# A change to a kernel

A Trainium2 kernel in raw Bass. Each change is traced through the code before it is run; then its result is given, and at the end why.

## The inputs

From the reference program:

~~~python
D_MODEL = 1024
BATCH = 1
SEQ = 512
DEPTH = 1
GRID_W = 64
CTX_LEN = 256
D_MIX = D_MODEL
C_CONV = D_MIX // 2
CONV_K = 31
N_HEADS = 8
QK_NOPE = 64
QK_ROPE = 32
V_DIM = 64
Q_LORA = 384
KV_LORA = 256
D_FF = 2816
FFN_K = 3
Q_BLOCK = 128
ROPE_THETA = 10000.0
LN_EPS = 1e-5
ALPHA = (2 * DEPTH) ** 0.25
BETA = (8 * DEPTH) ** -0.25
D_IN = 2 * C_CONV + Q_LORA + KV_LORA + QK_ROPE
SOFTMAX_SCALE = (QK_NOPE + QK_ROPE) ** -0.5
F32 = jnp.float32
RMS_EPS = 1e-6
N_ATTN_HEADS = 8
ATTN_HEAD_DIM = 64
ATTN_W = N_ATTN_HEADS * ATTN_HEAD_DIM
IDX_HEADS = 16
IDX_DIM = 32
IDX_Q = IDX_HEADS * IDX_DIM
TOPK_MAX = 256
Q_BLOCK_2 = 64
N_BUCKETS = 32
MAX_DISTANCE = 128
RWKV_HEADS = 8
RWKV_HEAD = 64
RWKV_W = RWKV_HEADS * RWKV_HEAD
DECAY_LORA = 64
ICLR_LORA = 64
GATE_LORA = 128
RWKV_IN = 3 * RWKV_W + DECAY_LORA + ICLR_LORA + GATE_LORA
GN_EPS = 64e-5
RWKV_START = 3 * ATTN_W + IDX_Q + IDX_DIM + IDX_HEADS
N_IN = RWKV_START + RWKV_IN + 2 * D_MODEL
N_EXPERTS = 64
N_GROUPS = 8
def setup_inputs(seed=0):
    out = dict(first_inputs(seed))
    for name, value in second_inputs(seed + 1).items():
        if name != "x":
            out[name + "_2"] = value
    return out
def setup_inputs(seed=0):
    import zlib
    import numpy as np
    out = dict(_drawn_inputs(seed))
    spreads = {}
    factors = {'conv_dw_b': 3.715,
     'conv_ln_b': 4.115,
     'q_norm_g': 5.28,
     'kv_norm_g': 3.186,
     'norm1_g_2': 3.768,
     'k_k_2': 64.0,
     'k_a_2': 5.123,
     'lnx_g_2': 36.528,
     'lnx_b_2': 44.16,
     'final_g_2': 7.494,
     'conv_ln_g': 2.814,
     'rel_bias_2': 5.876,
     'decay_up_2': 4.434,
     'norm2_g_2': 8.0,
     'router_bias_2': 7.524}
    for name, (base, spread) in spreads.items():
        noise = np.random.default_rng([zlib.crc32(name.encode()), seed]).standard_normal(out[name].shape)
        drawn = base * np.exp(spread * noise) if base else spread * noise
        out[name] = jnp.asarray(drawn.astype(out[name].dtype))
    for name, factor in factors.items():
        out[name] = (out[name] * factor).astype(out[name].dtype)
    return out
~~~

## The kernel

This version passes the check below. Parts that the changes do not touch are left out, as marked.

~~~python
from contextlib import ExitStack
import numpy as np
import concourse.bass as bass
from concourse import mybir
F32 = mybir.dt.float32
I32 = mybir.dt.int32
U32 = mybir.dt.uint32
ALU = mybir.AluOpType
ACT = mybir.ActivationFunctionType
AX = mybir.AxisListType
P = 128
D = 1024
KD = D // P
T = 512
# ... lines 15 to 24 left out
D_FF = 2816
NF = D_FF // P
# ... lines 27 to 29 left out
WS_COLS = 4096
# ... lines 31 to 35 left out
    at = 0
# ... lines 37 to 50 left out
        self.sem, self.n = ctx.enter_context(nc.semaphore(name)), 0
    def by(self, instruction, step=1):
        instruction.then_inc(self.sem, step)
        self.n += step
        return self.n
def link(engine, instruction, signal):
    engine.wait_ge(signal.sem, signal.by(instruction))
class Program:
    pass
class Memory:
    def __init__(self, tensor, size):
        self.tensor, self.free, self.place = tensor, [(0, size)], {}
    def buffer(self, name, shape):
        n = -(-int(np.prod(shape[1:])) // 8) * 8
        for i, (at, size) in enumerate(self.free):
# ... lines 66 to 77 left out
    def release(self, *names):
        for name in names:
            at, n, _ = self.place[name]
            self.free.append((at, n))
        merged = []
        for at, n in sorted(x for x in self.free if x[1]):
            if merged and merged[-1][0] + merged[-1][1] == at:
                merged[-1] = (merged[-1][0], merged[-1][1] + n)
            else:
                merged.append((at, n))
        self.free = merged
def setup(nc, ctx, dram):
    K = Program()
    K.dram = dram
    arena = ctx.enter_context(nc.sbuf_tensor("arena", [P, ARENA], F32))
    K.memory = Memory(arena, ARENA)
    K.dma_signal = lambda name: Signal(nc, ctx, name)
    sb = K.buffer = K.memory.buffer
    K.flag = lambda name: Signal(nc, ctx, name)
    K.ident = sb("ident", [P, P])
    K.ones = sb("ones", [P, P])
    K.cols = sb("cols", [P, NCOLS])
    K.ws = sb("ws", [P, 2, WS_COLS])
    K.mod = sb("mod", [P, MOD, 2])
    K.fold = sb("fold", [P, 8, KD])
    K.res = sb("res", [P, NT, D])
    K.row = sb("row", [P, 4, D])
    K.stats = sb("stats", [P, 6, 2, 6])
    K.mv = sb("mv", [P, 6, 2])
    K.rstd = sb("rstd", [P, 6])
    K.psum = ctx.enter_context(nc.psum_tensor("psum", [P, 8 * 512], F32))
    K.bank = [K.psum[:, 512 * i:512 * i + 512] for i in range(8)]
    K.ws_landed = [K.flag(f"ws_landed{i}") for i in range(2)]
    K.ws_issued = 0
    K.ws_freed = []
    K.ws_taken = 0
    K.act_step = K.flag("act_step")
    K.dve_step = K.flag("dve_step")
    K.pool_step = K.flag("pool_step")
    K.rows_landed = K.flag("rows_landed")
    return K
def new_signals(nc, K, owner, ctx):
    sems = K.own
    if sems:
        with nc.Block() as block:
            @block.gpsimd
            def _(pool):
                nums = sorted(x.sem.num for x in sems)
                first = nums[0]
                for a, b in zip(nums, nums[1:] + [None]):
                    if b != a + 1:
                        pool.sem_clear(range(first, a + 1))
                        first = b
        owner.close()
    K.own = []
    K.ws_freed = [None] * len(K.ws_freed)
# ... lines 134 to 136 left out
    K.flag = signal
def col(K, name, i=0, n=1):
# ... lines 139 to 145 left out
def stream_loop(K, sp, tiles, count, used):
    base = K.ws_issued
    stream(K, sp, tiles[0])
    stream(K, sp, tiles[1])
    with sp.Fori(1, count // 2) as i:
        for s in range(2):
            sp.wait_ge(used, i * 2 + (s - 1))
            src = tiles[bass.ds(i * 2 + s, 1)].rearrange("a p n -> (a p) n")
            sp.dma_start(K.ws[:, (base + s) % 2, 0:src.shape[1]], src).then_inc(K.ws_landed[(base + s) % 2].sem, 16)
# ... lines 155 to 157 left out
def take(K, pe):
    n = K.ws_taken
    pe.wait_ge(K.ws_landed[n % 2].sem, 16 * (n // 2 + 1))
    K.ws_taken += 1
    return K.ws[:, n % 2, :]
def take_in_loop(K, pe, i, s):
    n = K.ws_taken + s
    pe.wait_ge(K.ws_landed[n % 2].sem, i * 16 + 16 * (n // 2 + 1))
    return K.ws[:, n % 2, :]
def free(K, signal, value=None):
    K.ws_freed.append((signal.sem, signal.n if value is None else value))
# ... lines 169 to 171 left out
    for half in range(2):
        link(dve, dve.bn_stats(K.stats[:, j, half, :], src[:, 512 * half:512 * half + 512]), step)
    link(dve, dve.bn_aggr(K.mv[:, j, :], K.stats[:, j, :, :].rearrange("p a b -> p (a b)")), step)
ADA_TILES = 12
# ... lines 176 to 183 left out
        last = pe.matmul(out[:, 2 * (4 * n + c):2 * (4 * n + c) + 2], rows[:, P * c:P * c + P], sel, start=True, stop=True)
    return last
def phase_modulate(nc, K, ctx):
    d, sb = K.dram, K.buffer
    K.h1 = K.buffer("h1", [P, KD, KEYS])
    K.stage = sb("ada_w_stage", [P, 4, WS_COLS])
    K.part = sb("ada_part", [P, 2, 512])
    cx = sb("cx", [P, NCT, D])
    K.vec, K.vec2, K.sel = sb("ada_vec", [P, KD, 32]), sb("ada_vec2", [P, KD, 32]), sb("ada_sel", [P, 2])
    K.sel_rows = sb("ada_sel_rows", [P, P])
    small = K.flag("small_landed")
    xin = [K.flag(f"x_landed{j}") for j in range(NT + NCT)]
    K.ada_in = [K.flag(f"ada_landed{i}") for i in range(4)]
    used, copied = K.ada_used, K.ada_copied = K.flag("ada_used"), K.flag("ada_copied")
    zeroed, silu, sel_done = K.flag("ada_vec_zeroed"), K.flag("silu_c_done"), K.flag("ada_sel_done")
    summed = K.ada_columns_done = K.flag("ada_columns_done")
# ... lines 200 to 203 left out
    moved = [K.flag("h1_by_act"), K.flag("h1_by_dve")]
# ... lines 205 to 207 left out
    with nc.Block() as block:
        @block.tensor
        def _(pe):
            def turn(n):
                k, part = n // 2, n % 2
                if n >= 5:
                    pe.wait_ge(moved[(n - 5) % 2].sem, (n - 5) // 2 + 1)
# ... lines 215 to 218 left out
            pe.wait_ge(silu.sem, 1)
# ... lines 220 to 258 left out
        def _(act):
# ... lines 260 to 266 left out
            def copy(i):
                act.wait_ge(used.sem, i + 1)
                if i >= 2:
                    act.wait_ge(summed.sem, i - 1)
                copied.by(act.activation(K.part[:, i % 2, :], K.bank[i % 2], ACT.Copy))
            def move(n):
                act.wait_ge(turned.sem, n + 1)
                moved[0].by(act.activation(K.h1[:, n // 2, 0:CTX], ring(n)[:, 0:CTX], ACT.Identity,
                                           bias=K.mod[:, SH1 + n // 2, 1:2], scale=K.mod[:, SC1 + n // 2, 1:2]))
# ... lines 276 to 293 left out
        def _(dve):
# ... lines 295 to 306 left out
            for half in range(2):
                ks = slice(4 * half, 4 * half + 4)
                two = lambda ap: ap.rearrange("p (s k) -> p s k", s=2)[:, :, ks]
                dve.wait_ge(summed.sem, 2 * half + 2)
# ... lines 311 to 317 left out
class Taps:
    def __init__(self, K):
        self.K, self.conv = K, K.row[:, 2:4, :].rearrange("p a n -> p (a n)").rearrange("p (k t) -> p k t", k=4)
        self.next, self.last, self.left = [0] * 4, [None] * 4, 4 * CONV_K
    def more(self, dve, count, blocks):
        K, conv = self.K, self.conv
        for _ in range(min(count, self.left)):
# ... lines 325 to 335 left out
def phase_project(nc, K, ctx):
    d = K.dram
    sb = K.buffer
    K.vpad = sb("vpad", [P, 4, T + 2 * PAD])
    K.cq = sb("cq", [P, KQ, T])
    K.ckv = sb("ckv", [P, KKV, KEYS])
    K.kr = sb("kr", [P, KEYS])
    K.rope = sb("rope", [P, 2, T])
# ... lines 344 to 351 left out
    used, copied, summed = K.ada_used, K.ada_copied, K.ada_columns_done
    sum_bank = K.bank[7][:, 0:2 * MOD].rearrange("p (m v) -> p m v", v=2)
    K.tap = K.flag("conv_tap")
    K.taps = Taps(K)
# ... lines 356 to 363 left out
    with nc.Block() as block:
# ... lines 365 to 434 left out
        def _(act):
            def ada(n):
                if n < ADA_TILES:
                    act.wait_ge(used.sem, n + 1)
                    if n >= 6:
                        act.wait_ge(summed.sem, n - 1)
# ... lines 441 to 471 left out
        def _(dve):
# ... lines 473 to 480 left out
            dve.wait_ge(summed.sem, ADA_TILES)
# ... lines 482 to 505 left out
def phase_mix(nc, K, ctx):
    d = K.dram
    sb = K.buffer
    K.cat = sb("cat", [P, KD, T])
# ... lines 510 to 516 left out
    conv = K.taps.conv
    sig = K.flag
# ... lines 519 to 530 left out
        for lo, size in ((0, CTX), (CTX, T)):
# ... lines 532 to 540 left out
    S = [K.psum[:, 1024 * i:1024 * i + KEYS] for i in range(2)]
    PT = K.psum[:, 2048:2048 + KEYS]
    MEAN = 19
    with nc.Block() as block:
# ... lines 545 to 659 left out
        def _(pool):
            link(pool, pool.memset(qT[:, :, :], 0.0), q_zero)
            for h in range(HEADS):
                rows = low if h % 2 else high
# ... lines 664 to 673 left out
        def _(dve):
# ... lines 675 to 686 left out
            for t in range(2):
# ... lines 688 to 690 left out
                for r, h in enumerate((1, 3, 0, 2)):
                    rows = slice(32 * r, 32 * r + 32)
# ... lines 693 to 700 left out
            for n in range(UNITS + 1):
# ... lines 702 to 709 left out
                if MEAN + 2 <= n < MEAN + 4:
                    for k in (0, 1) if n == MEAN + 2 else (2, 3):
                        cent.by(dve.tensor_tensor(conv[:, k, :], conv[:, k, :], rs[:, :], ALU.subtract))
# ... lines 713 to 719 left out
                if MEAN + 10 <= n < MEAN + 12:
                    for k in (0, 1) if n == MEAN + 10 else (2, 3):
                        nrm.by(dve.tensor_tensor(conv[:, k, :], conv[:, k, :], rs[:, :], ALU.mult))
    K.memory.release("sq", "rs", "qr", "qs", "q_heads", "k_heads", "v", "probT", "nmax", "rsum", "vpad", "cq", "ckv", "kr", "rope")
EARLY = T // 2
def project_tokens(K, pe, lhs, tiles, per, mm, after):
    slots = [take(K, pe).rearrange("p (k n) -> p k n", k=per) for _ in range(tiles)]
    for t in range(NT):
        for half in range(2):
# ... lines 729 to 732 left out
        if t == NT - 1:
            for _ in range(tiles):
                free(K, mm)
# ... lines 736 to 740 left out
def turn_rows(K, pe, src, t, ready, turned):
    pe.wait_ge(ready.sem, t + 1)
    for k in range(KD):
        last = pe.transpose(K.psum[:, D * t + P * k:D * t + P * k + P], src[:, t, P * k:P * k + P], K.ident[:, :])
    turned.by(last)
def move_rows(K, act, t, add, mul, turned, moved):
    act.wait_ge(turned.sem, t + 1)
# ... lines 748 to 763 stand in the diff
            stream(K, sp, d["w_up"][1])
        @block.vector
        def _(dve):
            for t in range(NT):
                dve.wait_ge(mm.sem, t + 1)
                link(dve, dve.tensor_tensor(gated[:, :], K.psum[:, D * t:D * t + D], K.row[:, 0, :], ALU.mult), K.dve_step)
                link(dve, dve.tensor_tensor(K.res[:, t, :], K.res[:, t, :], gated[:, :], ALU.add), K.dve_step)
                norm_stats(K, dve, K.res[:, t, :], t, K.dve_step)
                link(dve, dve.tensor_scalar(K.rstd[:, t:t + 1], K.mv[:, t, 1:2], LN_EPS, None, ALU.add), var)
# ... lines 773 to 778 stand in the diff
                act.wait_ge(var.sem, t + 1)
                root.by(act.activation(K.rstd[:, t:t + 1], K.rstd[:, t:t + 1], ACT.Sqrt))
                if t:
                    move_rows(K, act, t - 1, 1, 0, turned, moved)
            move_rows(K, act, NT - 1, 1, 0, turned, moved)
# ... lines 784 to 796 stand in the diff
    col_bank = K.bank[7][:, 0:32].rearrange("p (m v) -> p m v", v=2)
    FIRST = 4
    with nc.Block() as block:
        @block.tensor
        def _(pe):
            def ada_end(j):
                pe.wait_ge(a2copy.sem, j + 1)
                if j < 4:
                    a2cols.by(ada_columns(pe, K.bank[7], K.part[:, j % 2, :], K.sel[:, :], j))
                else:
# ... lines 807 to 821 stand in the diff
                        pe.wait_ge(a2out.sem, 1)
                    ada_end(j - 1)
                if 0 <= j < ADA_TILES:
                    pe.wait_ge(a2in[j % 2].sem, 16 * (j // 2 + 1))
                    pe.wait_ge(a2copy.sem, j)
                    a2mm.by(ada_products(pe, K.bank[6], aw[:, j % 2, :], K.vec2))
        @block.sync
        def _(sp):
            par.by(sp.dma_start(taps[:, :, :], d["ffn_taps"].rearrange("p (n t) -> p n t", t=8)), 16)
            for n in range(2, NF):
                stream(K, sp, d["w_up"][n])
            stream(K, sp, d["w_down"][0])
            stream(K, sp, d["w_down"][1])
        @block.scalar
# ... lines 836 to 851 stand in the diff
                        act.wait_ge(a2cols.sem, j - 1)
# ... lines 853 to 874 stand in the diff
                    link(dve, dve.tensor_tensor(K.fold[:, 2, :], col_bank[:, KD:2 * KD, 0], col(K, "ada_b_2", KD, KD), ALU.add), K.dve_step)
                    link(dve, dve.tensor_scalar(K.fold[:, 2, :], K.fold[:, 2, :], 1.0, None, ALU.add), K.dve_step)
                    link(dve, dve.tensor_tensor(K.fold[:, 2, :], K.fold[:, 2, :], col(K, "norm1_g_2", 0, KD), ALU.mult), a2out)
# ... lines 878 to 888 stand in the diff
        @block.gpsimd
        def _(pool):
            def ada(j):
                if j >= 2:
                    pool.wait_ge(a2mm.sem, j - 1)
                a2in[j % 2].by(pool.dma_start(aw[:, j % 2, :], d["ada_w_2"][j]), 16)
            ada(0)
            ada(1)
            a2bias.by(pool.dma_start(K.arow[:, :, :].rearrange("p a n -> p (a n)"), d["ada_b_2"].rearrange("a b n -> (a b n)")[2 * D:6 * D].partition_broadcast(P)), 16)
            pool.wait_ge(K.gates_out.sem, 16)
            spread(K, pool, 0, d["gate_rows"][0, KD:2 * KD, :].rearrange("k p -> (k p)"))
            for slot, name in ((1, "b_down"), (2, "ln1_g"), (3, "ln1_b")):
                spread(K, pool, slot, d["rows"][ROWS.index(name)])
            pool.wait_ge(K.rows_landed.sem, K.rows_landed.n)
            r = [K.row[:, i, :] for i in range(4)]
# ... lines 904 to 906 left out
            link(pool, pool.tensor_scalar(r[2], r[2], ALPHA, 0.0, ALU.mult, ALU.add), K.pool_step)
            for t in range(NT):
                link(pool, pool.tensor_tensor(K.res[:, t, :], K.res[:, t, :], r[2], ALU.mult), K.pool_step)
                link(pool, pool.tensor_tensor(K.res[:, t, :], K.res[:, t, :], r[3], ALU.add), K.pool_step)
            for j in range(2, ADA_TILES):
# ... lines 912 to 918 stand in the diff
    mm, var, root, normed = sig("down_summed"), sig("var_2"), sig("root_2"), sig("normed_2")
    taken = sig("down_tile_used")
    squared, ms, root2, scaled = sig("x_squared"), sig("ms_2"), sig("root_rms"), sig("x_scaled")
    turned, moved = sig("turned_2"), sig("h_written_2")
    per = 4
    spare, early_in = sb("w_down_early", [P, per * D + (NF - 5 * per) * D]), sig("w_down_early_landed")
    spilled = K.dma_signal("mod_rows_in_dram")
    early = {2: spare[:, 0:per * D].rearrange("p (k n) -> p k n", n=D), 5: spare[:, per * D:].rearrange("p (k n) -> p k n", n=D)}
    with nc.Block() as block:
        @block.tensor
        def _(pe):
            def products(t, n, w, first=False, last=False):
                inner = range(per * n, min(per * n + per, NF))
                for half in range(2):
                    for k in inner:
                        out = pe.matmul(K.bank[2 * t + half], K.hmid[:, k, P * t:P * t + P], w[:, k % per, 512 * half:512 * half + 512],
                                        start=(first and k == inner[0]), stop=(last and k == inner[-1]))
                return out
            for n in range(2):
                w = take(K, pe).rearrange("p (k n) -> p k n", k=per)
                for t in range(NT):
                    last = products(t, n, w, first=(n == 0))
                taken.by(last)
                free(K, taken)
            pe.wait_ge(early_in.sem, 32)
            late = {}
            for t in range(NT):
                order = (3, 4, 2, 5) if t == NT - 1 else (2, 5, 3, 4)
                for n in order:
                    if t == 0 and n in (3, 4):
                        late[n] = take(K, pe).rearrange("p (k n) -> p k n", k=per)
                    last = products(t, n, late[n] if n in (3, 4) else early[n], last=(n == order[-1]))
                    if t == NT - 1 and n in (3, 4):
                        taken.by(last)
                        free(K, taken)
# ... lines 954 to 956 left out
            def in_ahead(blocks):
                pe.wait_ge(moved.sem, 2 * KD)
                at = K.ws_taken
                pe.wait_ge(K.ws_landed[at % 2].sem, 16 * (at // 2 + 1))
# ... lines 961 to 1012 left out
    K.rows_expected = K.rows_landed.n
# ... lines 1014 to 1017 left out
def phase_in2(nc, K, ctx):
    d, sb, sig = K.dram, K.buffer, K.flag
    K.sga = sb("gates_a", [P, KD, T])
    K.z = sb("z2", [P, NZ, T])
    K.gw = sb("gate_w", [P, 2, KD * P])
    K.gw_in = [sig("gate_w_landed0"), sig("gate_w_landed1")]
    K.v2 = sb("v2", [P, NT, T])
    K.toe = sb("toe", [P, HEADS, T])
    relb, hot, line = sb("relb", [33, HEADS]), sb("hot", [33, TOE]), sb("toe_line", [HEADS, TOE])
    summed, act_out, dve_out = sig("z_summed"), sig("z_out_act"), sig("z_out_dve")
    v_mm, v_out = sig("v2_summed"), sig("v2_out")
    rel_ms, rel_in, toe_mm, toe_sb, toe_dma = sig("relb_set"), K.dma_signal("relb_landed"), sig("toe_summed"), sig("toe_copied"), K.dma_signal("toe_moved")
    K.toe_dma = toe_dma
    filled = sig("expert_out_filled")
    with nc.Block() as block:
        @block.tensor
        def _(pe):
            for s in range(2):
                w = take_in_loop(K, pe, 0, s).rearrange("p (k m) -> p k m", k=KD)
                rest = slice(0 if s else EARLY, T)
                for b in range(4):
# ... lines 1039 to 1041 left out
                    last.then_inc(summed.sem, 1)
            with pe.Fori(1, 3) as i:
                for s in range(2):
                    w = take_in_loop(K, pe, i, s).rearrange("p (k m) -> p k m", k=KD)
                    for b in range(4):
# ... lines 1047 to 1049 left out
                        last.then_inc(summed.sem, 1)
            summed.n += 24
            K.ws_taken += 6
            for n in range(6):
                K.ws_freed.append((summed.sem, 4 * n + 4))
# ... lines 1055 to 1074 left out
        def _(sp):
# ... lines 1076 to 1080 left out
            base = K.ws_issued
            for n in range(4):
                sp.wait_ge(summed.sem, 4 * n + 4)
# ... lines 1084 to 1093 left out
        def _(act):
            act.sem_inc(act_out.sem, 4)
            with act.Fori(0, 3) as i:
                for n in range(4):
                    act.wait_ge(summed.sem, i * 8 + (2 * n + 1))
                    act.activation(K.z[:, bass.ds(i * 8 + 2 * n, 1), :].rearrange("p a t -> p (a t)"), K.bank[2 * n], ACT.Copy).then_inc(act_out.sem, 1)
            for b in (0, 2):
                act.wait_ge(summed.sem, 24 + b + 1)
                act.activation(K.z[:, 24 + b, :], K.bank[b], ACT.Copy).then_inc(act_out.sem, 1)
# ... lines 1103 to 1110 left out
        def _(dve):
            dve.sem_inc(dve_out.sem, 4)
            with dve.Fori(0, 3) as i:
                for n in range(4):
                    dve.wait_ge(summed.sem, i * 8 + (2 * n + 2))
                    dve.tensor_copy(K.z[:, bass.ds(i * 8 + (2 * n + 1), 1), :].rearrange("p a t -> p (a t)"), K.bank[2 * n + 1]).then_inc(dve_out.sem, 1)
            for b in (1, 3):
                dve.wait_ge(summed.sem, 24 + b + 1)
# ... lines 1119 to 1130 left out
TOPK, IDX_HEADS, IDX_DIM = min(256, T // 4), 16, 32
NEG, TAKEN = -3.0e38, -3.3e38
ATT_SCALE = 64 ** -0.5
def phase_sparse(nc, K, ctx):
    d, sb, sig = K.dram, K.buffer, K.flag
    K.att2 = sb("att2", [P, 4, T])
# ... lines 1137 to 1158 left out
    with nc.Block() as block:
        @block.tensor
        def _(pe):
# ... lines 1162 to 1164 left out
            def index_dots(m):
# ... lines 1166 to 1168 left out
                for j in range(2):
                    rows = slice(a + IDX_DIM * j, a + IDX_DIM * j + IDX_DIM)
# ... lines 1171 to 1351 left out
def phase_recur(nc, K, ctx):
    d, sb, sig = K.dram, K.buffer, K.flag
    s = sig
    row = K.row[:, :, :].rearrange("p a n -> p (a n)")
# ... lines 1356 to 1363 left out
    t1, t2, starts, xw = tile(3), tile(4), tile(6), tile(7)
    norm_bank = [K.bank[b] for b in (3, 4, 0, 1)]
    gr = row.rearrange("p (m t) -> p m t", m=KD)
    gr_mm, gr_sb, gr_out, K.attn_in = s("gate_r_summed"), s("gate_r_out"), K.dma_signal("gate_r_in_dram"), K.dma_signal("attn_branch_landed")
# ... lines 1368 to 1555 left out
    first_mm, first_out, corner_mm, corner_out, joined_mm, joined_out = (s(n) for n in ("first_turned", "first_turned_out", "corner", "corner_out", "joined", "joined_out"))
# ... lines 1557 to 1575 left out
    with nc.Block() as block:
        @block.tensor
        def _(pe):
            def mixed(c, g):
                for q in range(2):
                    for h in range(2):
                        rows = slice(64 * h, 64 * h + 64)
# ... lines 1583 to 1585 left out
            def small(h, q, bank, at, left, i, right, j):
                rows, out = slice(64 * h, 64 * h + 64), slice(64 * i, 64 * i + 64)
                return pe.matmul(K.bank[bank + h][out, at + 64 * q:at + 64 * q + 64], left[rows, q, 0, now.start + 64 * i:now.start + 64 * i + 64],
                                 right[rows, q, 0, now.start + 64 * j:now.start + 64 * j + 64], start=True, stop=True)
            for c in range(NCH):
# ... lines 1591 to 1604 left out
                for q in range(4):
                    for h in range(2):
                        rows = slice(64 * h, 64 * h + 64)
# ... lines 1608 to 1670 left out
                pe.wait_ge(first_out.sem, c + 1)
# ... lines 1672 to 1697 left out
        def _(act):
            for c in range(NCH):
# ... lines 1700 to 1711 left out
                act.wait_ge(first_mm.sem, c + 1)
# ... lines 1713 to 1730 left out
        def _(dve):
            dve.wait_ge(gr_out.sem, gr_out.n)
            dve.wait_ge(masks_halved.sem, 8)
            for c in range(NCH):
# ... lines 1735 to 1747 left out
                def mixed(g):
# ... lines 1749 to 1786 left out
def phase_branches(nc, K, ctx):
    d, sb, sig = K.dram, K.buffer, K.flag
    sga, arow = K.sga, K.row
# ... lines 1790 to 1792 left out
    sq, gated = sb("sq_gn", [P, 4, T]), sb("gated3", [P, D])
    K.h2 = sb("h2", [P, NT, D])
    K.route_in = [sb("router_w", [P, KD, EXPERTS]), sb("router_bias", [P, EXPERTS]), sb("route_const", [P, RC_N]), sb("tri", [P, P])]
    w_r, bias, const, tri = K.route_in
# ... lines 1797 to 1801 left out
    summed, act_out, dve_out = sig("branch_summed"), sig("branch_out_act"), sig("branch_out_dve")
    gvar, groot, gnormed = sig("gn_var"), sig("gn_root"), sig("gn_normed")
    rw_ready, mixed, mm = sig("rw_ready"), sig("mixed"), sig("w_out_summed")
    x2, squared, ms, root, scaled = sig("x2_ready"), sig("x2_squared"), sig("ms_h2"), sig("root_h2"), sig("h2_ready")
    turned, moved, h2_out = sig("turned_h2"), sig("h2_channels"), K.flag("h2_in_dram")
# ... lines 1807 to 1812 left out
    with nc.Block() as block:
        @block.tensor
        def _(pe):
# ... lines 1816 to 1836 left out
            pe.wait_ge(mixed.sem, KD)
            for n in range(KD, len(units)):
                read(pe, n)
            def logits(t):
                pe.wait_ge(moved.sem, t + 1)
# ... lines 1842 to 1872 left out
        def _(act):
# ... lines 1874 to 1876 left out
            for n, (kind, m) in enumerate(units):
# ... lines 1878 to 1882 left out
                act.wait_ge(summed.sem, n + 1)
# ... lines 1884 to 1893 left out
        def _(dve):
# ... lines 1895 to 1904 left out
            for n, (kind, m) in enumerate(units):
# ... lines 1906 to 1909 left out
                if kind == "at":
                    dve.wait_ge(summed.sem, n + 1)
                    dve_out.by(dve.tensor_tensor(sga[:, m, :], sga[:, m, :], K.bank[n % 8], ALU.mult))
                if kind == "rw":
                    if m == 0:
                        dve.wait_ge(gr_in.sem, 16)
                    dve.wait_ge(summed.sem, n + 1)
# ... lines 1917 to 1932 left out
EXPERTS, GROUPS, TOP_GROUPS, TOP = 64, 8, 4, 8
# ... lines 1934 to 1938 left out
LANES, LANE = 4, 32
NOWHERE = 1.0e6
RC_LOWER, RC_TOKEN, RC_LANE, RC_TRIP, RC_ROW, RC_TWOS, RC_EXPERT, RC_COUNT, RC_N = 0, 64, 68, 69, 70, 71, 103, 167, 295
def phase_route(nc, K, ctx):
    d, sb, sig = K.dram, K.buffer, K.flag
    w_r, bias, const, tri = K.route_in
    K.shared = sb("shared", [P, NT, D])
    K.weight, slot_f = sb("weight", [P, NT, TOP]), sb("slot_f", [P, NT, TOP])
    K.slot = sb("slot", [P, NT * TOP]).bitcast(U32)
    K.table = sb("block_table", [1, BLOCKS + 8]).bitcast(I32)
    K.tok = sb("block_tokens", [P, BLOCKS + 8]).bitcast(U32)
    K.source = sb("lane_sources", [P, LANES * LANE]).bitcast(U32)
# ... lines 1951 to 1956 left out
    full, fend, half, hend, hat, base, jump, got, got2 = (sb(f"r_{n}", [P, EXPERTS]) for n in ("full", "fend", "half", "hend", "hat", "base", "jump", "got", "got2"))
# ... lines 1958 to 1967 left out
    K.weigh_in = (tmp, slot_f, sc, eq)
# ... lines 1969 to 1975 left out
    K.steps_at = steps_at
# ... lines 1977 to 2189 left out
def phase_experts(nc, K, ctx):
    d, sb, sig = K.dram, K.buffer, K.flag
    U = UNROLL
# ... lines 2193 to 2195 left out
    rows, wrows = sb("e_rows", [P, 8]).bitcast(U32), sb("e_weight_rows", [P, 8]).bitcast(U32)
# ... lines 2197 to 2203 left out
    gu_mm, silu, product = sig("e_gu_summed"), sig("e_silu"), sig("e_product")
# ... lines 2205 to 2209 left out
    def steps(engine, step, last=None):
# ... lines 2211 to 2218 left out
    def blocks_done(engine, signal, i, s, off):
        first = s + off + 1
        if isinstance(i, int):
            if U * i + first > 0:
                engine.wait_ge(signal.sem, U * i + first)
        else:
            engine.wait_ge(signal.sem, i * U + first)
    def landed(engine, signals, i, s, off):
        at = s + off
# ... lines 2228 to 2243 left out
    with nc.Block() as block:
# ... lines 2245 to 2274 left out
        def _(act):
            def move_out(i, s):
                blocks_done(act, down_mm, i, s, -1)
                landed(act, out_dma, i, s, -1 - U)
                act.activation(out[:, (s - 1) % U, 0:512], K.bank[5], ACT.Copy).then_inc(out_act.sem, 1)
            def step(i, s):
                blocks_done(act, gu_mm, i, s, 0)
                blocks_done(act, product, i, s, -U)
                act.activation(g[:, s, :], K.bank[2 + s][:, 0:E_FF], ACT.Silu).then_inc(silu.sem, 1)
# ... lines 2284 to 2286 left out
                act.activation(ht[:, s, :], K.bank[7][:, 0:E_FF], ACT.Copy).then_inc(ht_out.sem, 1)
# ... lines 2288 to 2294 left out
        def _(dve):
# ... lines 2296 to 2310 left out
            def step(i, s):
# ... lines 2312 to 2314 left out
                dve.tensor_tensor(h[:, s, :], g[:, s, :], K.bank[2 + s][:, E_FF:2 * E_FF], ALU.mult).then_inc(product.sem, 1)
# ... lines 2316 to 2328 left out
        def _(pool):
            def gather(i, s, off):
                blocks_done(pool, turned, i, s, off - U)
                b = (s + off) % U
                pool.tensor_copy(rows[:, b:b + 1], K.tok[:, at(i, s + off)]).then_inc(row_step.sem, 1)
# ... lines 2334 to 2337 left out
            def load(i, s, used, to, src, index, ready, landed_):
# ... lines 2339 to 2343 left out
                done = s + 1 if s < U - 1 else LANES
                pool.wait_ge(ready.sem, LANES * i + done if isinstance(i, int) else i * LANES + done)
# ... lines 2346 to 2370 left out
    K.memory.release("slot_f", "r_score", "r_tmp", "r_eq", "e_gu", "e_down", "e_x", "e_xt", "e_g", "e_h", "e_ht", "e_out", "e_rows", "e_weight_rows", "e_wait_for")
def phase_combine(nc, K, ctx):
    d, sb, sig = K.dram, K.buffer, K.flag
    RING, ON_DVE = 16, 3
    ON_PE = TOP - ON_DVE
    yg, out, gated = sb("c_rows", [P, RING, D]), sb("c_out", [P, NT, D]), sb("c_gated", [P, D])
# ... lines 2377 to 2379 left out
    row_in, used, x3, squared, ms, root, done, stored = (sig(n) for n in ("final_landed", "c_used", "x3", "x3_squared", "x3_ms", "x3_root", "out_ready", "out_stored"))
    diag_in, summed, first = sig("c_diagonal_ready"), sig("c_summed"), sig("c_sum_read")
# ... lines 2382 to 2384 left out
    with nc.Block() as block:
        @block.gpsimd
        def _(pool):
            for n in range(NT * TOP):
                if n >= RING:
                    pool.wait_ge((summed if on_pe(n - RING) else used).sem, mine(n - RING))
# ... lines 2391 to 2393 left out
        def _(pe):
            for t in range(NT):
                if t >= 2:
                    pe.wait_ge(first.sem, t - 1)
# ... lines 2398 to 2406 left out
        def _(dve):
            for t in range(NT):
# ... lines 2409 to 2416 left out
                dve.wait_ge(summed.sem, ON_PE * (t + 1))
                first.by(dve.tensor_tensor(gated[:, :], s, banks(t), ALU.add))
                dve.wait_ge(first.sem, first.n)
# ... lines 2420 to 2438 left out
        def _(sp):
            row_in.by(sp.dma_start(gate_row[:, :], d["mod_rows"][3].partition_broadcast(P)), 16)
            row_in.by(sp.dma_start(frow[:, :], d["rows"][ROWS.index("final_g_2")].partition_broadcast(P)), 16)
            for t in range(NT):
                sp.wait_ge(done.sem, t + 1)
# ... lines 2444 to 2449 left out
        K = setup(nc, ctx, d)
        K.own = []
# ... lines 2452 to 2475 left out
def _rope_tables():
    rows = np.arange(T) // 64
# ... lines 2478 to 2492 left out
def lay_out(**inputs):
# ... lines 2494 to 2532 left out
    taps = np.concatenate([a["ffn_dw_w"], a["ffn_dw_b"][None]]).reshape(4, 2, NF, P)
    o["ffn_taps"] = np.ascontiguousarray(taps.transpose(3, 2, 1, 0)).reshape(P, NF * 8)
    down = a["w_down"].reshape(NF, P, D)
    last = NF % 4
# ... lines 2537 to 2581 left out
~~~

## The check

Each version is built for the chip and then run in the instruction-level simulator with its race detector on. The run must end, and the outputs must be finite and agree with the reference within bounds. A version can fail by a data race, a semaphore race, a deadlock, NaN or inf, wrong values, a read of memory that it has not written, or a refusal by the build. The simulator fills memory that was never written with NaN and refuses most reads of bytes that still belong to an earlier tile.

## Change 1, to the kernel above

~~~diff
--- before.py
+++ after.py
@@ -748,16 +748,70 @@
     for k in range(KD):
         moved.by(act.activation(K.h[:, k, P * t:P * t + P], K.psum[:, D * t + P * k:D * t + P * k + P], ACT.Identity,
                                 bias=K.fold[:, add, k:k + 1], scale=K.fold[:, mul, k:k + 1]))
+KH = KD // 2
+LO, HI = slice(0, EARLY), slice(EARLY, T)
+def mix_tokens(K, dve, pair, mixed):
+    lo, hi = slice(P * pair, P * pair + P), slice(EARLY + P * pair, EARLY + P * pair + P)
+    b11, b12, b21, b22 = K.h[:, 0:KH, lo], K.h[:, 0:KH, hi], K.h[:, KH:KD, lo], K.h[:, KH:KD, hi]
+    t1, t2, t4 = (x[:, :, lo] for x in K.h_mixed)
+    link(dve, dve.tensor_tensor(t1, b12, b11, ALU.subtract), mixed)
+    link(dve, dve.tensor_tensor(b12, b22, b12, ALU.subtract), mixed)
+    link(dve, dve.tensor_tensor(t2, b22, t1, ALU.subtract), mixed)
+    link(dve, dve.tensor_tensor(t4, b21, t2, ALU.subtract), mixed)
+def up_tile(K, at):
+    slot = K.ws[:, at % 2, :]
+    w = slot[:, 0:KD * 2 * P].rearrange("p (k m) -> p k m", k=KD)
+    sums = slot[:, KD * 2 * P:KD * 2 * P + 3 * KH * P].rearrange("p (s k m) -> p s k m", s=3, k=KH)
+    return w, sums
+def mix_weights(K, dve, at, summed):
+    dve.wait_ge(K.ws_landed[at % 2].sem, 16 * (at // 2 + 1))
+    w, sums = up_tile(K, at)
+    a11, a12, a21, a22 = w[:, 0:KH, 0:P], w[:, KH:KD, 0:P], w[:, 0:KH, P:2 * P], w[:, KH:KD, P:2 * P]
+    link(dve, dve.tensor_tensor(sums[:, 0], a21, a22, ALU.add), summed)
+    summed.by(dve.tensor_tensor(sums[:, 1], sums[:, 0], a11, ALU.subtract))
+    link(dve, dve.tensor_tensor(a21, a11, a21, ALU.subtract), summed)
+    summed.by(dve.tensor_tensor(sums[:, 2], a12, sums[:, 1], ALU.subtract))
+def quarters(K, n):
+    base = 1536 * (n % 2)
+    return [K.psum[:, base + EARLY * i:base + EARLY * i + EARLY] for i in range(6)]
+def quarter_pair(K, n, i):
+    base = 1536 * (n % 2) + EARLY * i
+    return K.psum[:, base:base + T].rearrange("p (a t) -> p a t", a=2)
+def product(pe, out, w, x):
+    for k in range(KH):
+        last = pe.matmul(out, w[:, k, :], x[:, k, :], start=(k == 0), stop=(k == KH - 1))
+    return last
+def join_first(dve, K, n, rows):
+    first = rows[:, 1, HI].unsqueeze(1).to_broadcast([P, 2, EARLY])
+    return dve.tensor_tensor(rows[:, :, LO], first, quarter_pair(K, n, 0), ALU.add)
+def join_second(dve, K, n, rows):
+    shared = rows[:, 1, LO].unsqueeze(1).to_broadcast([P, 2, EARLY])
+    return dve.tensor_tensor(rows[:, :, HI], shared, quarter_pair(K, n, 3), ALU.add)
+def join_third(dve, K, n, rows):
+    shared = rows[:, 1, HI].unsqueeze(1).to_broadcast([P, 2, EARLY])
+    return dve.tensor_tensor(rows[:, 1, :].rearrange("p (a t) -> p a t", a=2), shared, quarter_pair(K, n, 2), ALU.add)
+def join_last(dve, K, n, rows):
+    return dve.tensor_tensor(rows[:, 0, HI], rows[:, 0, HI], quarters(K, n)[5], ALU.add)
 def phase_output(nc, K, ctx):
     d, sb, sig = K.dram, K.buffer, K.flag
     K.h = sb("h", [P, KD, T])
     gated = sb("gated", [P, D])
+    K.hmid = sb("hmid", [P, NF + 2, T])
+    K.h_mixed = [sb(f"h_mixed{i}", [P, KH, EARLY]) for i in range(3)]
+    K.mixed, K.w_mixed, K.first_mm = sig("tokens_mixed"), sig("weights_mixed"), sig("up_first_summed")
+    up_at = K.ws_taken + 2
     mm, var, root, normed = sig("w_o_summed"), sig("var_1"), sig("root_1"), sig("normed_1")
     turned, moved = sig("turned_1"), sig("h_written_1")
     with nc.Block() as block:
         @block.tensor
         def _(pe):
             project_tokens(K, pe, K.cat, 2, 4, mm, lambda t: turn_rows(K, pe, K.res, t, normed, turned))
+            for n in range(2):
+                pe.wait_ge(K.ws_landed[(up_at + n) % 2].sem, 16 * ((up_at + n) // 2 + 1))
+                w, _ = up_tile(K, up_at + n)
+                pe.wait_ge(moved.sem, (2 + n) * KD)
+                product(pe, quarters(K, n)[0], w[:, KH:KD, 0:P], K.h[:, KH:KD, LO])
+                K.first_mm.by(product(pe, quarters(K, n)[5], w[:, 0:KH, 0:P], K.h[:, 0:KH, LO]))
         @block.sync
         def _(sp):
             stream(K, sp, d["w_up"][0])
@@ -773,6 +827,9 @@
                 dve.wait_ge(root.sem, t + 1)
                 link(dve, dve.reciprocal(K.rstd[:, t:t + 1], K.rstd[:, t:t + 1]), K.dve_step)
                 normed.by(dve.tensor_scalar(K.res[:, t, :], K.res[:, t, :], K.mv[:, t, 0:1], K.rstd[:, t:t + 1], ALU.subtract, ALU.mult))
+            dve.wait_ge(moved.sem, 3 * KD)
+            mix_tokens(K, dve, 0, K.mixed)
+            mix_weights(K, dve, up_at, K.w_mixed)
         @block.scalar
         def _(act):
             for t in range(NT):
@@ -784,13 +841,16 @@
     K.memory.release("gated", "cat")
 def phase_ffn_up(nc, K, ctx):
     d, sb, sig = K.dram, K.buffer, K.flag
-    K.hmid = sb("hmid", [P, NF, T])
     aw = sb("ada2_stage", [P, 2, WS_COLS])
     K.arow = sb("arow", [P, 4, D])
-    conv = sb("ffn_conv", [P, 3, 2, T])
+    value = [K.ws[:, 0, WS_COLS - T:WS_COLS], K.ws[:, 1, WS_COLS - T:WS_COLS], sb("ffn_value", [P, T])]
     taps = sb("ffn_taps", [P, NF, 8])
-    par, summed, seed, conved, gated, done = (sig(n) for n in (
-        "taps_landed", "up_summed", "centre_tap", "ffn_conved", "ffn_silu", "hmid_written"))
+    par, seed, conved, gated, done = (sig(n) for n in ("taps_landed", "centre_tap", "ffn_conved", "ffn_silu", "hmid_written"))
+    raw_mm, sixth_mm, fifth_mm, third_mm = sig("up_tile_used"), sig("up_sixth_summed"), sig("up_fifth_summed"), sig("up_third_summed")
+    first_out, join1, join2, join3, join4 = (sig(n) for n in ("up_first_out", "up_c11", "up_u3_u4", "up_c2", "up_c12"))
+    at = K.ws_taken
+    rows = lambda n: K.hmid[:, n + 1:n + 3, :]
+    conv = lambda n: (K.hmid[:, n, :], value[n % 3])
     a2in = [K.dma_signal("ada2_landed0"), K.dma_signal("ada2_landed1")]
     a2bias, n2in = K.dma_signal("ada2_bias"), K.dma_signal("norm2_g_landed")
     a2mm, a2copy, a2cols, a2rows, a2out = (sig(n) for n in ("ada2_used", "ada2_copied", "ada2_columns", "ada2_rows", "ada2_rows_out"))
@@ -807,15 +867,25 @@
                     if j > 4:
                         pe.wait_ge(a2out.sem, j - 3)
                     a2rows.by(pe.matmul(K.bank[7], K.sel_rows[:, :], K.part[:, j % 2, :], start=True, stop=True))
+            t1, t2, t4 = K.h_mixed
             for n in range(NF):
-                w = take(K, pe)[:, 0:KD * 2 * P].rearrange("p (k m) -> p k m", k=KD)
-                if n >= 3:
-                    pe.wait_ge(conved.sem, 4 * (n - 2))
-                for half in range(2):
-                    for k in range(KD):
-                        last = pe.matmul(K.bank[2 * (n % 3) + half], w[:, k, P * half:P * half + P], K.h[:, k, :], start=(k == 0), stop=(k == KD - 1))
-                    summed.by(last)
-                free(K, summed)
+                take(K, pe)
+                w, sums = up_tile(K, at + n)
+                p2, p6, p4, p5, p7, p13 = quarters(K, n)
+                if n >= 2:
+                    pe.wait_ge(join4.sem, n - 1)
+                    product(pe, p2, w[:, KH:KD, 0:P], K.h[:, KH:KD, LO])
+                    K.first_mm.by(product(pe, p13, w[:, 0:KH, 0:P], K.h[:, 0:KH, LO]))
+                if n == 0:
+                    pe.wait_ge(K.mixed.sem, 8)
+                product(pe, p4, w[:, KH:KD, P:2 * P], t4)
+                pe.wait_ge(K.w_mixed.sem, 4 * n + 4)
+                raw_mm.by(product(pe, p7, w[:, 0:KH, P:2 * P], K.h[:, 0:KH, HI]))
+                free(K, raw_mm)
+                sixth_mm.by(product(pe, p6, sums[:, 1], t2))
+                fifth_mm.by(product(pe, p5, sums[:, 0], t1))
+                pe.wait_ge(first_out.sem, n + 1)
+                third_mm.by(product(pe, p13, sums[:, 2], K.h[:, KH:KD, HI]))
                 j = n - FIRST
                 if 1 <= j <= ADA_TILES:
                     if j == 5:
@@ -836,16 +906,19 @@
         def _(act):
             act.wait_ge(par.sem, 16)
             def silu(n):
-                act.wait_ge(conved.sem, 4 * n + 2)
-                gated.by(act.activation(conv[:, n % 3, 0, :], conv[:, n % 3, 0, :], ACT.Silu))
-            for n in range(NF):
+                act.wait_ge(conved.sem, 4 * n + 4)
+                gated.by(act.activation(conv(n)[0], conv(n)[0], ACT.Silu))
+            def first_copy(n):
+                act.wait_ge(K.first_mm.sem, n + 1)
+                first_out.by(act.activation(rows(n)[:, 1, HI], quarters(K, n)[5], ACT.Copy))
+            def seeds(n):
                 if n >= 3:
                     act.wait_ge(done.sem, n - 2)
-                for half in range(2):
-                    act.wait_ge(summed.sem, 2 * n + half + 1)
-                    seed.by(act.activation(conv[:, n % 3, half, :], K.bank[2 * (n % 3) + half], ACT.Identity, bias=taps[:, n, 4 * half + 3:4 * half + 4],
+                for half in (1, 0):
+                    act.wait_ge((join4, join3)[half].sem, n + 1)
+                    seed.by(act.activation(conv(n)[half], rows(n)[:, half, :], ACT.Identity, bias=taps[:, n, 4 * half + 3:4 * half + 4],
                                            scale=taps[:, n, 4 * half + 1:4 * half + 2]))
-                j = n - FIRST
+            def modulation(j):
                 if 0 <= j < ADA_TILES:
                     act.wait_ge(a2mm.sem, j + 1)
                     if 2 <= j < 6:
@@ -853,22 +926,31 @@
                     if j >= 6:
                         act.wait_ge(a2rows.sem, j - 5)
                     a2copy.by(act.activation(K.part[:, j % 2, :], K.bank[6], ACT.Copy))
-                if n % 2:
+            first_copy(0)
+            for n in range(NF + 1):
+                if n:
+                    seeds(n - 1)
+                if n + 1 < NF and n == 0:
+                    first_copy(1)
+                if 2 <= n < NF:
+                    first_copy(n)
+                modulation(n - 1 - FIRST)
+                if n and (n - 1) % 2:
+                    silu(n - 2)
                     silu(n - 1)
-                    silu(n)
         @block.vector
         def _(dve):
-            def product(n):
+            def gate_value(n):
                 dve.wait_ge(gated.sem, n + 1)
-                done.by(dve.tensor_tensor(K.hmid[:, n, :], conv[:, n % 3, 0, :], conv[:, n % 3, 1, :], ALU.mult))
-            for n in range(NF):
-                for half in range(2):
-                    dve.wait_ge(seed.sem, 2 * n + half + 1)
-                    c, u = conv[:, n % 3, half, :], K.bank[2 * (n % 3) + half]
+                done.by(dve.tensor_tensor(K.hmid[:, n, :], conv(n)[0], conv(n)[1], ALU.mult))
+            def side_taps(n):
+                for order, half in enumerate((1, 0)):
+                    dve.wait_ge(seed.sem, 2 * n + order + 1)
+                    c, u = conv(n)[half], rows(n)[:, half, :]
                     for to, fr, tap in ((slice(1, T), slice(0, T - 1), 0), (slice(0, T - 1), slice(1, T), 2)):
                         link(dve, dve.scalar_tensor_tensor(out=c[:, to], in0=u[:, fr], scalar=taps[:, n, 4 * half + tap:4 * half + tap + 1], in1=c[:, to],
                                                            op0=ALU.mult, op1=ALU.add), conved)
-                j = n - FIRST - 1
+            def modulation(j):
                 if j == 4:
                     dve.wait_ge(a2cols.sem, 4)
                     link(dve, dve.tensor_tensor(K.fold[:, 3, :], col_bank[:, 0:KD, 0], col(K, "ada_b_2", 0, KD), ALU.add), K.dve_step)
@@ -878,11 +960,28 @@
                     dve.wait_ge(a2bias.sem, 16)
                 if 4 <= j < ADA_TILES:
                     dve.wait_ge(a2rows.sem, j - 3)
-                    at = K.arow[:, (j - 4) // 2, 512 * (j % 2):512 * (j % 2) + 512]
-                    link(dve, dve.tensor_tensor(at, at, K.bank[7], ALU.add), a2out)
-                if n % 2:
-                    product(n - 1)
-                    product(n)
+                    row = K.arow[:, (j - 4) // 2, 512 * (j % 2):512 * (j % 2) + 512]
+                    link(dve, dve.tensor_tensor(row, row, K.bank[7], ALU.add), a2out)
+            mix_tokens(K, dve, 1, K.mixed)
+            for n in range(NF + 1):
+                if n:
+                    dve.wait_ge(third_mm.sem, n)
+                    dve.wait_ge(join2.sem, n)
+                    join4.by(join_last(dve, K, n - 1, rows(n - 1)))
+                    side_taps(n - 1)
+                if n + 1 < NF:
+                    mix_weights(K, dve, at + n + 1, K.w_mixed)
+                modulation(n - 1 - FIRST - 1)
+                if n and (n - 1) % 2:
+                    gate_value(n - 2)
+                    gate_value(n - 1)
+                if n < NF:
+                    dve.wait_ge(first_out.sem, n + 1)
+                    dve.wait_ge(sixth_mm.sem, n + 1)
+                    link(dve, join_first(dve, K, n, rows(n)), join1)
+                    dve.wait_ge(fifth_mm.sem, n + 1)
+                    link(dve, join_second(dve, K, n, rows(n)), join2)
+                    join3.by(join_third(dve, K, n, rows(n)))
             dve.wait_ge(n2in.sem, 16)
             link(dve, dve.tensor_scalar(K.arow[:, 2, :], K.arow[:, 2, :], 1.0, None, ALU.add), K.dve_step)
             link(dve, dve.tensor_tensor(K.arow[:, 2, :], K.arow[:, 2, :], aw[:, 0, 0:D], ALU.mult), K.dve_step)
@@ -912,7 +1011,7 @@
                 ada(j)
             pool.wait_ge(a2mm.sem, ADA_TILES)
             n2in.by(pool.dma_start(aw[:, 0, 0:D], d["norm2_g"].partition_broadcast(P)), 16)
-    K.memory.release("ffn_taps", "ffn_conv", "ada2_stage", "ada_part", "ada_vec", "ada_vec2", "ada_sel", "ada_sel_rows")
+    K.memory.release("h_mixed0", "h_mixed1", "h_mixed2", "ffn_value", "ffn_taps", "ada2_stage", "ada_part", "ada_vec", "ada_vec2", "ada_sel", "ada_sel_rows")
 def phase_ffn_down(nc, K, ctx):
     d, sb, sig = K.dram, K.buffer, K.flag
     gated, z = sb("gated2", [P, D]), sb("z", [P, NT, D])
~~~

### Trace

1. The diff, hunk by hunk.
- Helpers: `mix_tokens` (rewrites `K.h`, writes `K.h_mixed`), `up_tile` (columns 0:2048 are weights, 2048:3584 are `sums` of a `K.ws` slot), `mix_weights`, `quarters` (six 256-column PSUM pieces), `product`, four joins.
- `phase_output`: allocates `hmid` [P, 24, T] and three `h_mixed`; signals `mixed`, `w_mixed`, `first_mm`; PE runs two early products for n = 0, 1; DVE mixes token pair 0 and weight tile 0.
- `phase_ffn_up` setup: `hmid` allocation moves away; `ffn_conv` gives way to `value`, two thirds of it in `K.ws` columns 3584:4096; new signals.
- PE loop: seven products, `raw_mm` frees the slot in place of `summed`.
- ACT: `first_copy`, `seeds`, `modulation`, `silu`.
- DVE: joins, side taps, weight mixing, modulation, gate.
- Release list: the new names.

2. Is the algebra right? With A11 = `w[:,0:KH,0:P]`, S1 = A21+A22, S2 = S1-A11, S3 = A11-A21 (over a21), S4 = A12-S2. Tokens: T1 = B12-B11, T3 = B22-B12 (over b12), T2 = B22-T1, and `t4` = B21-T2, the negated T4. `join_first` gives rows[0,LO] = P1+P2 and rows[1,LO] = P1+P6; `join_second` adds P5 and P7 to the latter; `join_third` adds the negated P4 and P5; `join_last` adds P3. These are the four Winograd results. Values close.

3. Are PSUM pieces free when the early products write? n=0: pieces 0 and 5 lie in banks 0 and 2, holding rows t = 0, 1; `moved >= 2*KD` covers them and `h[.., LO]`. n=1: base 1536, pieces in banks 3 and 5; bank 5 belongs to t = 2, and the wait is 3*KD. Closed. Reuse at n >= 2 waits `join4 >= n-1`, after every reader of set n-2.

4. Do two groups in one bank disturb each other? Bank 2 holds p7 and p13. Each `product` opens with `start=True` and completes before the next starts, and the Trainium skill's PSUM page says such a start clears bits, not data. The P1 sum survives until `first_copy`; P3 then overwrites p13 after `first_out >= n+1`. Values hold.

5. What about bank sharing across engines? `pe.wait_ge(K.w_mixed.sem, 4 * n + 4)` is the only wait before p7 writes bank 2, while ACT's `first_copy(n)` may be reading p13 in bank 2. Weights n are mixed one DVE trip before `first_out(n)` is awaited, so that wait gives no order. Likewise `join_second` reads pieces 3 and 4, so bank 2, after `fifth_mm`, while P3 writes bank 2. The same PSUM page says two engines in one bank and quadrant collide even at disjoint columns. Nothing printed orders either pair: a possible B, depending on how the checker treats disjoint columns.

6. Does `hmid` overlay work? rows(n) = hmid[n+1], hmid[n+2]; conv(n)[0] = hmid[n]. For n=1: seed half 0 writes hmid[1] after `join4 >= 2`, which DVE issues after `side_taps(0)`, the last reader of rows(0)[0] = hmid[1]. `first_copy(n)` writes hmid[n+2], which nothing earlier uses. For n=21 rows are 22 and 23, inside 24. Closed.

7. Counts. `mixed`: four per pair, 8 for both, matching `>= 8`. `w_mixed`: four per tile, 4n+4. Seeds: order half 1, half 0, two per n; side taps read in the same order, and `conved` reaches 4n+4 before `silu(n)`. `up_at = K.ws_taken + 2` agrees with `at` after two w_o tiles. Closed.

8. Does a refilled slot meet its remaining readers, in the middle? Trip n=5: `raw_mm.by(product(pe, p7, ...))` then `free(K, raw_mm)`. A refill with `w_up[7]` covers 2048 columns (KD*2P), so `sums` at 2048:3584 and `value` at 3584:4096 are untouched. `mix_weights` for tile 7 rewrites `sums` in DVE trip 6 after `third_mm >= 6`, the last use of tile 5's sums. Middle trips close.

9. Does this hold at the last trips? The SP queue is unchanged: after `stream(K, sp, d["w_up"][n])` up to 21 come `stream(K, sp, d["w_down"][0])` and `[1]`. Their tiles are read in `phase_ffn_down` as `take(K, pe).rearrange("p (k n) -> p k n", k=per)` with per = 4 and n = D: 4096 columns, the whole slot. The body of `stream` is left out; the only release recorded for tile 20 is `raw_mm >= 21`.

10. After `raw_mm` reaches 21, PE still has p6 with `sums[:, 1]`, p5 with `sums[:, 0]` and P3 with `sums[:, 2]` of tile 20, in columns 2048:3584 of the very slot that `w_down[0]` fills. P3 even waits for `first_out`. No printed wait puts the DMA behind `third_mm`. The read and the write are unordered.

11. The same for `value`. n=21 uses `value[0]`, slot 0 columns 3584:4096: `seeds(21)` writes it after `join3 >= 22`, later than `raw_mm >= 22`, and side taps and `gate_value(21)` use it later still. Both slots are open to w_down by then. n=19 uses `value[1]` in slot 1; its gate product comes in DVE trip 20, before `join2` of 20, and is not tied to `raw_mm` 21 or 22 either. The old code's `summed` release came after all reads of the tile, with convolution storage outside `K.ws`; the new release guards only the first 2048 columns.

12. Could a block end save it? Both streams are issued inside this block's SP queue, so no barrier lies between them and these accesses. Semaphore waits form no cycle: tile 1's `first_copy` precedes `seeds(0)`, and `mix_weights(n+1)` precedes the joins of n.

13. Weighing: the w_down loads over the last tiles' sums and over `value` are unordered on every schedule; the bank-2 sharing of step 5 is a further conflict and falls under the same letter. Wrong values may follow, but the race detector should report the unordered accesses first. The forecast is a data race.

Verdict before the run: it fails with a data race (chance of passing: 5 in 100).

### Result

The version failed with a data race.

~~~text
PsumBankConflict: PSUM bank conflict (core 0): PE WRITE(psum) and the earlier Activation READ(psum) both use PSUM bank 2, partitions 0-31, and nothing orders them: the earlier instruction is Activation instruction #203 and engine PE is only synchronized with Activation instructions through #202.
Prior Instruction I-3483 : ACT Activation wait:S[up_first_summed]>=1 out=[dt.float32@arena_set+27688:[[52800, 128], [1, 256]]] in=[dt.float32@psum_set+1280:[[4096, 128], [1, 256]], 0, 1, 0] func=ActivationFunctionType.Copy  update:S[up_first_out]++1
Current Instruction I-2588 :  PE Matmult wait:S[weights_mixed]>=4 out=[dt.float32@psum_set+1024:[[4096, 128], [1, 256]]] in=[dt.float32@arena_set+21544:[[52800, 128], [1, 256]], dt.float32@arena_set+680:[[52800, 128], [1, 128]]] start_tensor_calc=True stop_tensor_calc=False tile_size=(128, 128) tile_position=(0, 0) 
~~~

## Trying a fix

Step 5 names this fault: PE instruction I-2588 writes p7 at psum 1024 while Activation I-3483, `first_copy(0)`, reads p13 at 1280, both in bank 2. Ordering must cover that pair, its `join_second` against P3, and the slot reuse of steps 9 to 11.

~~~diff
--- before.py
+++ after.py
@@ -881,9 +881,12 @@
                 product(pe, p4, w[:, KH:KD, P:2 * P], t4)
                 pe.wait_ge(K.w_mixed.sem, 4 * n + 4)
+                pe.wait_ge(first_out.sem, n + 1)
                 raw_mm.by(product(pe, p7, w[:, 0:KH, P:2 * P], K.h[:, 0:KH, HI]))
-                free(K, raw_mm)
+                if n < NF - 2:
+                    free(K, raw_mm)
+                else:
+                    free(K, done, NF)
                 sixth_mm.by(product(pe, p6, sums[:, 1], t2))
                 fifth_mm.by(product(pe, p5, sums[:, 0], t1))
-                pe.wait_ge(first_out.sem, n + 1)
                 third_mm.by(product(pe, p13, sums[:, 2], K.h[:, KH:KD, HI]))
                 j = n - FIRST
@@ -981,4 +984,5 @@
                     link(dve, join_first(dve, K, n, rows(n)), join1)
                     dve.wait_ge(fifth_mm.sem, n + 1)
+                    dve.wait_ge(third_mm.sem, n + 1)
                     link(dve, join_second(dve, K, n, rows(n)), join2)
                     join3.by(join_third(dve, K, n, rows(n)))
~~~

p7 now follows `first_out`, and `join_second` follows P3, so bank 2 has no unordered pair. The last two slots are released by `done` at 22, behind every use of sums and `value`. The waits add no cycle: `first_copy(n)` needs only the joins of tile n-1, and P3 needs no join of tile n. The left-out body of `stream` and a fault hidden so far remain the risks; passing is likelier than not. Chance of passing: 77 in 100.

The patched version passed the check.

The patched version passed in the simulator; it was not run on a chip. The try's "needs only the joins of tile n-1" leaves waits out: `first_copy(n)` also waits for `first_mm` at n+1, and `seeds`, `silu` and `modulation` stand before it in ACT's queue. All of these depend only on work that PE and DVE issue before the new waits of tile n, so there is still no cycle. The patch cures the reported conflict and gives up the overlaps of p7 with the copy and of `join_second` with P3. `free(K, done, NF)` over-orders slot 1, which needs only `third_mm` 22 and `done` 20; the kept `fifth_mm` wait is redundant. No run tested that hunk or the `third_mm` wait alone, and the release rests on the left-out `stream` body.

## Why change 1 failed

The rule comes from the message, which names "PSUM bank 2, partitions 0-31": two engines' accesses to one PSUM bank on the same 32-partition quadrant must be ordered. Before the change each sum of a tile filled a whole bank, `K.bank[2 * (n % 3) + half]`: ACT read it after `summed`, and PE wrote it again only after `conved`. With quarter pieces, a wait per piece no longer covers the bank.

A chip would be exposed too: the Trainium skill's PSUM page says that a TensorE write and a ScalarE read overlapping in one bank and quadrant raise `PSUM_COLLISION`, disjoint columns included, and that colliding reads mostly return wrong data. Whether they overlap in time at n = 0 was not run.

The trace in hindsight. The forecast was right. Step 5 names the reported pair. It errs in "is the only wait before p7 writes bank 2": n = 0 also waits `mixed` 8, n >= 2 `join4`, and `take` the landed tile; none covers the copy. Step 13 rests the forecast mainly on the w_down loads and calls the bank-2 sharing "a further conflict"; the message reports bank 2, at n = 0, and so settles step 5's doubt about disjoint columns. Steps 9 to 11 rest on the left-out body of `stream`; their fault is likely real, but no run showed it. The patched version orders those loads behind `done`.

To carry over. When PSUM outputs shrink to 256 columns so that two share a bank, check each access against every access by another engine to the neighbouring piece on the same 32-partition quadrant, two reads included, and require an order between them: the later access must come behind the completion of the earlier one.
